# A change to a kernel

A Trainium2 kernel in raw Bass. Each change is traced through the code before it is run; then its result is given, and at the end why.

## The inputs

From the reference program:

~~~python
D_MODEL = 1024
BATCH = 1
SEQ = 256
DEPTH = 1
MOBA_HEADS = 8
MOBA_HEAD_DIM = 64
MOBA_BLOCK = 256
MOBA_TOPK = 3
MOBA_QCHUNK = 64
SWA_Q_HEADS = 8
SWA_KV_HEADS = 2
SWA_HEAD_DIM = 64
SWA_WINDOW = 128
SWA_BLOCK = 128
MEM_HEADS = 4
MEM_HEAD_DIM = 128
MEM_LEN = 256
NUM_BUCKETS = 32
MAX_EXACT = NUM_BUCKETS // 2
REL_MAX_DISTANCE = 128
N_SELF_HEADS = MOBA_HEADS + SWA_Q_HEADS
FFN_HIDDEN = 2816
CONV_WIDTH = 3
RMS_EPS = 1e-6
MOBA_W = MOBA_HEADS * MOBA_HEAD_DIM
SWA_QW = SWA_Q_HEADS * SWA_HEAD_DIM
SWA_KVW = SWA_KV_HEADS * SWA_HEAD_DIM
MEM_W = MEM_HEADS * MEM_HEAD_DIM
IN_SPLITS = (MOBA_W, MOBA_W, MOBA_W, SWA_QW, SWA_KVW, SWA_KVW, MEM_W, D_MODEL, D_MODEL, D_MODEL)
IN_WIDTH = 3 * MOBA_W + SWA_QW + 2 * SWA_KVW + MEM_W + 3 * D_MODEL
DEPTH_2 = 2
CTX_LEN = 256
GRID_W = 64
N_HEADS = 8
HEAD_DIM = 64
V_DIM = 2 * HEAD_DIM
QK_W = N_HEADS * 2 * HEAD_DIM
ATTN_WIDTH = N_HEADS * V_DIM
N_FGROUPS = 4
FGROUP_DIM = 128
FOURIER_WIDTH = N_FGROUPS * FGROUP_DIM
def setup_inputs(seed=0):
    out = dict(first_inputs(seed))
    for name, value in second_inputs(seed + 1).items():
        if name != "x":
            out[name + "_2"] = value
    return out
def setup_inputs(seed=0):
    import zlib
    import numpy as np
    out = dict(_drawn_inputs(seed))
    spreads = {}
    factors = {'ffn_conv_b': 3.426,
     'b_mod_2': 7.388,
     'b_gate_2': 27.836,
     'lam_params_2': 8.0,
     'subln_g_2': 5.131}
    for name, (base, spread) in spreads.items():
        noise = np.random.default_rng([zlib.crc32(name.encode()), seed]).standard_normal(out[name].shape)
        drawn = base * np.exp(spread * noise) if base else spread * noise
        out[name] = __import__('jax').numpy.asarray(drawn.astype(out[name].dtype))
    for name, factor in factors.items():
        out[name] = (out[name] * factor).astype(out[name].dtype)
    return out
~~~

## The kernel

This version passes the check below. Parts that the changes do not touch are left out, as marked.

~~~python
import math
from contextlib import ExitStack
import numpy as np
import concourse.bass as bass
from concourse import mybir
P = 128
D = 1024
KD = D // P
S = 256
T = 2 * S
F = 2816
KF = F // P
EPS = 1e-6
LAYERS = 2
# ... lines 15 to 19 left out
DOWN_KT = KF // 2
# ... lines 21 to 24 left out
CTX, LAT = 0, 1
ROWS = {}
ROW_TILES = [
# ... lines 28 to 65 left out
        at = C_DFT + 2 * HALF * tt
# ... lines 67 to 83 left out
class Plan:
    def __init__(self):
        self.total, self.before = {}, {}
    def add(self, step, **counts):
        self.before[step] = dict(self.total)
        for k, n in counts.items():
            self.total[k] = self.total.get(k, 0) + n
    def at(self, step, key):
# ... lines 92 to 98 stand in the diff
        self.per, self.bodies, self.gpb, self.banks = per, blocks // per, gpb, banks
        self.blocks, self.ring = blocks, ring
        self.first = plan.total.get("blk", 0)
# ... lines 102 to 108 left out
        self.shift, self.shift_halves = shift if shift else (None, 0)
# ... lines 110 to 112 left out
        self.acc, self.whole = acc, whole
        self.acc0, self.square0 = plan.total.get("acc", 0), plan.total.get("sqd", 0)
        counts = {f"b{b}": self.bodies * uses for b in banks if counted}
# ... lines 116 to 121 stand in the diff
        counts["mod_steps"] = PAIR_STEPS * self.n_pairs + KD * self.shift_halves
# ... lines 123 to 128 stand in the diff
            return []
        n = self.mod - (1 if isinstance(i, int) and self.mod == 2 and self.shift and i == self.bodies - 1 else 0)
        return [tuple(i * (self.mod * by) + (first + (m - self.skipped - self.mod * back) * by)
                      for first, by in ((self.first_pair, 1), (self.first_step, PAIR_STEPS)))
                for m in range(n)]
    def done(self, i, n):
        return self.g0 + self.gpb * self.per * i + n
# ... lines 136 to 152 left out
    def freed(self, i, c, t):
# ... lines 154 to 159 stand in the diff
    plan, gemms = Plan(), {}
    def gemm(name, src, blocks, per=2, kt=KD, cols=BLK, gpb=2, banks=(0, 1, 2, 3), **kinds):
        gemms[name] = Gemm(plan, name, src, blocks, per, kt, cols, gpb, banks, **kinds)
    def norm(name, kind, summed=False, halves=1):
        plan.add(name, sq=0 if summed else KD, sums=1 if summed else KD, diag=1, bc=1, xn=KD * halves, b4=1, **kind)
    def late_norm(name, passes=KD, halves=2):
        plan.add(name, sums=1, diag=1, bc=1, xn=KD * halves, b4=1, u=passes,
                 early=KD, free=KD - 1, scaled=2)
# ... lines 168 to 171 left out
    def pairs(w):
        return lambda j, c: w[:, bass.ds(j * BLK + c * F, BLK)].rearrange("(k p) n -> p k n", p=P)
    def down(w):
        return lambda j, c: w[c * DOWN_KT * P:(c + 1) * DOWN_KT * P, bass.ds(j * P, P)] \
            .rearrange("(k p) n -> p k n", p=P)
# ... lines 177 to 190 left out
    for n, w in enumerate(("w_branch_moba", "w_branch_swa", "w_branch_mem")):
        gemm(f"branch{n}", cols(a[w][0], 0), 4, kt=4, mod=1 if n > 0 else 0, mod_bodies=range(1), ring=4)
    for n in range(3):
        gemm(f"gates1_{n}", cols(w_in, 2816 + n * D), 4, mod=1, mod_bodies=range(2 if n < 2 else 1), counted=n < 2)
# ... lines 195 to 201 stand in the diff
    norm("n_ffn_post", TO_X, summed=True)
    for l in range(LAYERS):
        last = l == LAYERS - 1
        w = a["w_in_2"][l]
        halves = 1 if last else 2
# ... lines 207 to 215 left out
        first = late_norm(f"n1_{l}", passes=2 * KD // halves)
# ... lines 217 to 228 left out
        gemm(f"attn_out_{l}", cols(a["w_attn_out_2"][l], 0), 4, mod=0 if last else 1, counted=False)
        plan.add(f"mod_{l}2", turn=1, b7=1)
# ... lines 231 to 237 stand in the diff
             mod=0 if last else 2, acc=2, whole=not last, shift=None if last else (f"n0_{l + 1}", 2),
             ring=4 if last else 2)
# ... lines 240 to 245 left out
    for st in gemms.values():
# ... lines 247 to 249 left out
def two_blocks(nc, a, out):
    f32, f32r = mybir.dt.float32, mybir.dt.float32r
    ACT, ALU, AX = mybir.ActivationFunctionType, mybir.AluOpType, mybir.AxisListType
    plan, gemms = make_plan(a)
# ... lines 254 to 256 left out
    with ctx:
        def sb(name, shape, dt=f32, on=ctx):
            return on.enter_context(nc.sbuf_tensor(name, shape, dt))
        def sem(name):
            return ctx.enter_context(nc.semaphore(name))
        raw = [sb(f"raw{n}", [P, 2048]) for n in range(2)]
        w_hi = [sb(f"w_hi{n}", [P, 2048], f32r) for n in range(2)]
# ... lines 264 to 271 stand in the diff
        col = sb("col", [P, N_COLS])
# ... lines 273 to 278 left out
        mod_g = sb("mod_g", [P, 3, KD, 2])
        shift = sb("shift", [P, 2, 2])
# ... lines 281 to 289 left out
        work = sb("work", [P, 4, T], on=w0)
# ... lines 291 to 318 left out
        rows = sb("rows", [P, len(ROW_TILES), P], on=boot)
# ... lines 320 to 334 left out
        p_t = xn[:, :, :].rearrange("p s (k q) -> p s k q", k=2)
# ... lines 336 to 343 stand in the diff
        q2 = sb("q2", [P, KD, T], on=a2q)
        a2q.close()
        m_hi = sb("m_hi", [P, KD, T], f32r, on=a2)
# ... lines 347 to 374 left out
        bank = [ctx.enter_context(nc.psum_tensor(f"bank{b}", [P, 512], f32)) for b in range(8)]
        gathered = bank[6][:, :].rearrange("p (h n) -> p h n", h=2)
        def hidden(name):
            return (hid1_hi, hid1_lo) if name == f"up_{LAYERS - 1}1" else (hid2_hi, hid2_lo)
# ... lines 379 to 399 left out
        group_done = sem("group_done")
        taken = [sem(f"taken{b}") for b in range(8)]
# ... lines 402 to 428 left out
        u_ready = sem("u_ready")
# ... lines 430 to 435 stand in the diff
        hid_part = sem("hid_part")
# ... lines 437 to 491 left out
        def late_work(w):
            return lambda t: work[:, t, 0:w]
# ... lines 494 to 696 left out
        def _(act):
            table_calls = [0]
            load_rows(act, True)
            def hi_half(st, i, c, t):
                n, _ = st.loaded(i, c)
                act.activation(st.half(t, w_hi[(st.first + c) % 2]), st.half(t, raw_of(st, n)), ACT.Copy).then_inc(hi_ready, 1)
# ... lines 703 to 705 left out
            def split(s, halves=(0, 1)):
# ... lines 707 to 712 left out
                for t in halves:
                    if s >= 2:
                        old = [q for q in stream if q.first <= s - 2 < q.first + q.blocks][0]
                        q = s - 2 - old.first
                        whole = old.kt != st.kt or old.cols != st.cols
                        act.wait_ge(group_done, old.freed(q // old.per, q % old.per, 1 if whole else t))
                    hi_half(st, 0, s - st.first, t)
            def split_two_ahead(st, i, c, final, halves=(0, 1)):
                if final and c + 2 >= st.per:
                    return split(st.first + st.per * (st.bodies - 1) + c + 2, halves)
                block_loaded(st, i, c + 2)
                for t in halves:
                    act.wait_ge(group_done, st.freed(i, c, t))
                    hi_half(st, i, c + 2, t)
            def split_half(st, c, t):
# ... lines 728 to 734 stand in the diff
                        act.wait_ge(table_set, i + (table_calls[0] + 1))
                        act.activation(table_pick[:, 0:1], eps[0:1, 0:1], table).then_inc(table_set, 1)
                def body(i, final):
# ... lines 738 to 746 stand in the diff
                    first(st, lambda: pick_table(0))
                start = 0 if first is None else 1
                if unrolled or st.bodies - 1 == start + 1:
                    for i in range(start, st.bodies - 1):
                        body(i, False)
                elif st.bodies - 1 > start:
                    with act.Fori(start, st.bodies - 1) as i:
                        body(i, False)
# ... lines 755 to 761 stand in the diff
                act.activation(table_pick[:, 0:1], eps[0:1, 0:1], ACT.Sqrt).then_inc(table_set, 1)
                table_calls[0] += 1
                def tile(i, t, final):
                    n = i * tiles + t
# ... lines 766 to 771 stand in the diff
                    else:
                        act.wait_ge(acc_step, n + (st.acc0 + 1))
                        act.activation(bank[4][:, 0:w].rearrange("p (o t) -> p o t", o=1), src, ACT.Square).then_inc(square_done, 1)
                    if gain is not None:
                        act.activation(fin[:, at, :], src, ACT.Copy, scale=col[:, bass.ds(n + COL[gain], 1)]).then_inc(fin_ready, 1)
                    if nxt is None:
                        return
                    act.wait_ge(early_lo, n + (plan.at(nxt, "early") + 1))
# ... lines 780 to 788 left out
                def body(i, final):
# ... lines 790 to 792 left out
                    for c in range(st.per):
                        for t in range(2):
                            if final and beside is not None:
                                beside(c, t)
                            done = 2 * c + t if st.per == 2 else c // 2
                            due = st.per == 2 or (c % 2 == 1 and t == 1)
                            last = final and c == st.per - 1 and t == 1
# ... lines 800 to 901 left out
            def late_rows(dst, cols):
                def evac(st, t):
# ... lines 904 to 914 stand in the diff
            def token_sum(n, tt):
                act.activation(work[:, 2 * tt:2 * tt + 2, :].rearrange("p s t -> p (s t)"), tok[:, n, tt, :], ACT.Square,
                               accum_out=tok_sum[:, n, tt:tt + 1]).then_inc(tok_summed, 1)
            def token_root(dst, n, first, last):
                act.wait_ge(tok_summed, 2 * n + last)
                act.activation(dst, tok_sum[:, n, first:last], ACT.Sqrt, bias=eps[:, 0:1], scale=1.0 / D).then_inc(tok_root, 1)
# ... lines 921 to 1000 left out
            def out_hi1(n):
                rows, tile = out_place(n)
                act.wait_ge(o_done, n + 1)
                act.activation(o1_hi[rows, tile, :], bank[4 + n % 2][rows, 0:S], ACT.Copy).then_inc(o_part, 1)
# ... lines 1005 to 1013 left out
            def gates(w, bias=None):
                def evac(st, i, c):
                    for t in range(2):
                        b = 2 * c + t
                        act.wait_ge(group_done, st.done(i, b + 1))
# ... lines 1019 to 1025 left out
            squares("n_ffn", lambda k: x[:, k, S:T], lambda k: [(updated, k + 1)])
            mean_root("n_ffn", S, KD)
# ... lines 1028 to 1034 stand in the diff
                    b = 2 * c + t
                    act.activation(work[:, b, 0:S], bank[b][:, 0:S], ACT.Identity,
                                   bias=col[:, bass.ds(at + COL["conv_b"], 1)],
                                   scale=col[:, bass.ds(at + COL["conv_w2"], 1)]).then_inc(cv_first, 1)
                if c == 0:
                    act.wait_ge(hid_ready, i * 2 + 1)
# ... lines 1041 to 1052 stand in the diff
            for k in range(KD):
                act.wait_ge(xn_ready, plan.at("n0_0", "xn") + k + 1)
                act.activation(u_hi[:, k, S:T], normed(k)[:, 0:S], ACT.Identity, bias=mod[:, k, LAT:LAT + 1]).then_inc(u_part, 1)
            def layer(l):
                both, q_h, m_h = [CTX, LAT], halves_of(l, "q"), halves_of(l, "merge")
                wq, wm = S * len(q_h), S * len(m_h)
                base = KF * (1 + 2 * l)
# ... lines 1060 to 1121 left out
                def copy_pt(n):
                    h, half, qb = units[n]
                    kt = 4 if half == LAT else 2
# ... lines 1125 to 1158 left out
                        square_out(n - 3)
# ... lines 1160 to 1167 stand in the diff
                    rows_gemm(f"down_{l}1", x, m_h, f"n0_{l + 1}")
            for l in range(LAYERS):
# ... lines 1170 to 1177 left out
        def _(dve):
# ... lines 1179 to 1331 left out
            def gemm(name, evac=None, unrolled=False, first=None):
                st = gemms[name]
                if evac is None and not st.mod:
                    return
                def body(i, **final):
                    for pair, step in st.pairs(i):
                        mod_pair(st, pair, step)
                    if evac is not None:
                        evac(st, i, **final)
                if first is not None:
                    first(st)
                start = 0 if first is None else 1
                if unrolled or st.bodies <= 2:
                    for i in range(start, st.bodies):
                        body(i)
                else:
                    with dve.Fori(start, st.bodies) as i:
                        body(i)
            def rows_gemm(name, tile, beside=None):
                st = gemms[name]
                def body(i, final):
                    pairs = st.pairs(i)
                    if final and beside is not None:
                        beside()
                    for t in range(st.acc):
                        if st.per == 4:
                            for pair, step in pairs[t:t + 1]:
                                mod_pair(st, pair, step)
                        if final and st.whole and t == (0 if st.per == 2 and st.shift_halves == 2 else 1):
                            shift_products(st.shift)
                        tile(st, i, t, final)
                if st.bodies == 2:
                    body(0, False)
                else:
                    with dve.Fori(0, st.bodies - 1) as i:
                        body(i, False)
                body(st.bodies - 1, True)
# ... lines 1369 to 1476 left out
            def out1(n):
                rows, tile = out_place(n)
# ... lines 1479 to 1494 left out
            for n in range(2):
# ... lines 1496 to 1506 stand in the diff
            rows_gemm("w_out", copy_y(1))
            norm_x("n_mix_post", "g_mix_post")
            dve.wait_ge(updated, KD)
            norm_u("n_ffn", lambda k: x[:, k, S:T], "g_ffn_pre", S)
            def split_hidden(i, t, base, src, hi, lo):
# ... lines 1512 to 1520 stand in the diff
                                             work[:, b, 1:S], ALU.mult, ALU.add).then_inc(cv_mid, 1)
                    dve.wait_ge(cv_mid, i * 4 + (b + 1))
                    dve.scalar_tensor_tensor(work[:, b, 2:S], bank[b][:, 0:S - 2], col[:, bass.ds(at + COL["conv_w0"], 1)],
                                             work[:, b, 2:S], ALU.mult, ALU.add).then_inc(taken[b], 1)
                for t in range(2):
# ... lines 1526 to 1528 left out
                    dve.tensor_tensor(prod, prod, work[:, 2 + t, 0:S], ALU.mult).then_inc(hid_prod, 1)
# ... lines 1530 to 1533 left out
            def modulation(l, i):
# ... lines 1535 to 1541 left out
                ins.then_inc(taken[7], 1)
                dve.wait_ge(taken[7], plan.at(f"mod_{l}{i}", "b7") + 2)
# ... lines 1544 to 1554 stand in the diff
                        dve.wait_ge(hid_prod, i * 2 + (base + t + 1))
                        at = bass.ds(i * 2 + t, 1)
                        hi, lo = hidden(name)
                        split_hidden(i, t, base, prod.rearrange("p (o t) -> p o t", o=1), hi[:, at, 0:w], lo[:, at, 0:w])
                def first(st):
                    if st.late is None:
                        ada_norm("n0_0")
                    else:
# ... lines 1563 to 1569 stand in the diff
                    for h in halves:
                        lo = (h - halves[0]) * S
# ... lines 1572 to 1577 stand in the diff
                        early_rest(nxt, at, i * st.acc + t, bank[5])
                return tile
            def context_rows():
                x0, u0 = plan.at("ctx_norm", "xn"), plan.at("ctx_norm", "u")
                dve.wait_ge(bcast_done, plan.at("ctx_norm", "bc") + 1)
                for k in range(KD + 1):
                    if k < KD:
                        if k >= 2:
                            dve.wait_ge(u_ready, u0 + k - 1)
                        dve.scalar_tensor_tensor(normed(k)[:, 0:S], x[:, k, 0:S], mod_a[:, 0, k, CTX:CTX + 1], bank[5][:, 0:S],
                                                 ALU.mult, ALU.mult).then_inc(xn_ready, 1)
                    if k >= 1:
                        j = k - 1
                        dve.wait_ge(u_part, u0 + j + 1)
                        dve.scalar_tensor_tensor(u_lo[:, j, 0:S], normed(j)[:, 0:S], mod[:, j, CTX:CTX + 1],
                                                 u_hi[:, j, 0:S].bitcast(f32), ALU.add, ALU.subtract).then_inc(u_ready, 1)
            modulation(0, 0)
# ... lines 1595 to 1601 stand in the diff
                wq, wm, last = S * len(q_h), S * len(m_h), l == LAYERS - 1
                ffn(f"up_{l}0", KF * (1 + 2 * l), T)
# ... lines 1604 to 1612 left out
                def rotate(n):
# ... lines 1614 to 1617 left out
                    dve.tensor_tensor(tmp, tmp, sin, ALU.mult).then_inc(dve_step, 1)
# ... lines 1619 to 1622 left out
                def channels(n):
                    g, h = four_unit(l, n)
                    tmp = bank[6][:, 0:S]
                    hi, lo = yf_hi[:, g, h * S:(h + 1) * S], yf_lo[:, g, h * S:(h + 1) * S]
# ... lines 1627 to 1692 left out
                def merge(st, i):
                    for b in range(4):
                        j = 4 * i + b
                        n = 4 * KD + 3 * KD * l + 3 * j
                        m, hi, lo = bank[b][:, 0:wm], m_hi[:, j, span(m_h)], merged_lo(j)[:, span(m_h)]
                        dve.wait_ge(group_done, st.done(i, b + 1))
                        dve.scalar_tensor_tensor(m, attention_gate[:, j, span(m_h)], 1.0, m, ALU.add, ALU.mult).then_inc(merge_step, 1)
                        dve.wait_ge(merge_step, n + 1)
                        dve.tensor_tensor(m, fourier(j)[:, span(m_h)], m, ALU.add).then_inc(merge_step, 1)
                        dve.wait_ge(merge_step, n + 2)
                        dve.tensor_copy(hi, m).then_inc(merge_step, 1)
                        dve.wait_ge(merge_step, n + 3)
                        dve.tensor_tensor(lo, m, hi.bitcast(f32), ALU.subtract).then_inc(merged_ready, 1)
                gemm(f"attn_out_{l}", merge)
# ... lines 1707 to 1717 stand in the diff
            dve.reciprocal(rms[:, 1, 0:S // P], rms[:, 0, 0:S // P]).then_inc(diag_ready, 1)
            dve.wait_ge(diag_ready, plan.at("n_final", "diag") + 1)
            for n in DVE_CHUNKS:
                dve.wait_ge(boot_done, 18 + n // 2 + 1)
                dve.tensor_scalar(rows_out[:, n % 2, n // 2 * 512:(n // 2 + 1) * 512], bank[CHUNK_BANKS[n]][:, :],
                                  rms[:, 1, n % 2:n % 2 + 1], None, ALU.mult).then_inc(chunk_copied[n], 1)
        @block.tensor
        def _(pe):
            def claim(step, b, nth=0):
# ... lines 1727 to 1729 left out
            def three(dst, hi, lo, m_hi, m_lo, first, final, swap=False):
# ... lines 1731 to 1736 stand in the diff
            def modulate(l, i):
# ... lines 1738 to 1754 left out
            def gemm(name, block_of, ready=None, unrolled=False, late=None, final=None):
                st = gemms[name]
                def body(i, ready=None, begin=0):
                    for c in range(begin, st.per):
                        slot = (st.first + c) % 2
                        if ready is not None and c == begin:
                            block_of(st, i, c, slot, ready)
                        else:
                            block_of(st, i, c, slot)
                if late is not None:
                    late(st)
                    if st.late is not None:
                        body(0, ready, 1)
                    body(1)
                    if st.bodies > 2:
                        with pe.Fori(2, st.bodies) as i:
                            body(i)
                elif (st.shift or final is not None) and st.bodies > 2:
                    with pe.Fori(0, st.bodies - 1) as i:
                        body(i)
                    if final is not None:
                        final()
                    body(st.bodies - 1)
                elif unrolled or st.bodies == 1:
                    for i in range(st.bodies):
                        body(i, ready if i == 0 else None)
                elif ready is not None:
                    body(0, ready)
                    with pe.Fori(1, st.bodies) as i:
                        body(i)
                else:
                    with pe.Fori(0, st.bodies) as i:
# ... lines 1787 to 1796 stand in the diff
                        pe.wait_ge(lo_ready, st.parts(i, c, 1))
                        for t in range(2):
                            claim(st, i, 2 * c + t)
                        for k in range(st.kt):
                            ready(k, 0)
# ... lines 1802 to 1813 stand in the diff
                    for t in range(2):
                        pe.wait_ge(lo_ready, st.parts(i, c, t))
                        claim(st, i, 2 * c + t)
                        for k in range(st.kt):
                            ins = part(t, k)
                        ins.then_inc(group_done, 1)
                        if after is not None:
                            after((2 * i + c) * 2 + t)
                return block_of
            def hidden_tile(base):
                def claim(st, i, b):
                    if b < 2:
                        claim_tile(st, i, b)
                    else:
                        pe.wait_ge(hid_ready, i * 2 + (base + b - 2))
                return claim
            def merge_tile(n0):
                def claim(st, i, b):
# ... lines 1832 to 1836 left out
            def token_rows(t0, tiles, after=None):
                def block_of(st, i, c, slot):
                    pe.wait_ge(lo_ready, st.parts(i, c, 1))
                    for t in range(tiles):
# ... lines 1841 to 1848 left out
                        if t % 2 == 1:
                            ins.then_inc(group_done, 1)
# ... lines 1851 to 1859 stand in the diff
                    for k in range(DOWN_KT):
                        if k in (0, DOWN_HALF):
# ... lines 1862 to 1874 stand in the diff
                if not summed:
# ... lines 1876 to 1880 left out
                for n, part in enumerate(parts):
# ... lines 1882 to 1885 left out
                    else:
                        if n == 0:
                            pe.wait_ge(acc_step, plan.at(name, "acc") + 1)
# ... lines 1889 to 1895 left out
            def spread(name, w):
                pe.wait_ge(diag_ready, plan.at(name, "diag") + 1)
                claim(name, 5)
                for t in range(w // P):
                    ins = pe.transpose(bank[5][:, t * P:(t + 1) * P], rms[:, 1, t:t + 1].broadcast_to([P, P]), ident)
                ins.then_inc(bcast_done, 1)
            def late_block(name, cols, width, claim_of, after):
                e0 = plan.at(name, "early")
                def emit(st):
                    slot = st.first % 2
# ... lines 1906 to 1934 left out
            def u_tile(name):
                return lambda k, part: pe.wait_ge((u_part, u_ready)[part], plan.at(name, "u") + k + 1)
# ... lines 1937 to 2083 left out
            for n, units_done in enumerate((8, 16, 20)):
                pe.wait_ge(o_ready, units_done)
                gemm(f"branch{n}", features(lambda k, n=n: o1_hi[:, 4 * n + k, :], lambda k, n=n: o1_lo[:, 4 * n + k, :], S),
                     unrolled=True)
# ... lines 2088 to 2093 left out
            gemm("w_out", features(lambda k: o1_hi[:, k, :], lambda k: o1_lo[:, k, :], S), merged_tile(0))
            column_sums("n_mix_post", S)
# ... lines 2096 to 2104 stand in the diff
                    slot = (st.first + c) % 2
                    at = slice(k * BLK + t * P, k * BLK + (t + 1) * P)
                    return three(bank[2 * c + t][:, cols], w_hi[slot][:, at], w_lo[slot][:, at], u_hi[:, k, cols], u_lo[:, k, cols],
                                 k == 0, k == KD - 1)
                def latent(c, k):
                    for t in range(2):
                        ins = terms(c, t, k, slice(S, T))
                        if k == KD - 1:
                            ins.then_inc(group_done, 1)
# ... lines 2114 to 2139 left out
            def layer(l):
# ... lines 2141 to 2273 left out
                gemm(f"attn_out_{l}", features(lambda k: o2_hi[:, k, m_cols], lambda k: o2_lo[:, k, m_cols], wm,
                                               claim=merge_tile(KD * (1 + l))), head_ready, unrolled=True)
                pe.wait_ge(merged_ready, KD * (1 + l) + 6)
                modulate(l, 2)
# ... lines 2278 to 2288 stand in the diff
                    def with_rows(st, i, c, slot):
                        strips(st, i, c, slot)
# ... lines 2291 to 2328 left out
~~~

## The check

Each version is built for the chip and then run in the instruction-level simulator with its race detector on. The run must end, and the outputs must be finite and agree with the reference within bounds. A version can fail by a data race, a semaphore race, a deadlock, NaN or inf, wrong values, a read of memory that it has not written, or a refusal by the build. The simulator fills memory that was never written with NaN and refuses most reads of bytes that still belong to an earlier tile.

## Change 1, to the kernel above

~~~diff
--- before.py
+++ after.py
@@ -92,7 +92,7 @@
         return self.before[step].get(key, 0)
 class Gemm:
     def __init__(self, plan, name, src, blocks, per, kt, cols, gpb, banks, mod=0, mod_bodies=None, acc=0, whole=False,
-                 shift=None, token_major=False, counted=True, uses=1, late=None, ring=2):
+                 shift=None, token_major=False, counted=True, uses=1, late=None, ring=2, apart=0):
         self.token_major = token_major
         self.late = late
         self.name, self.src, self.kt, self.cols = name, src, kt, cols
@@ -116,6 +116,7 @@
         for n in range(blocks):
             key = f"raw{self.raw_slot(0, n)}"
             counts[key] = counts.get(key, 0) + 1
+        counts["apart"] = apart
         counts["pair_mod"] = self.n_pairs
         counts["turn"] = 1 if shift else 0
         counts["b7"] = 1 if shift else 0
@@ -123,6 +124,7 @@
         counts["sqd"] = acc * self.bodies
         counts["acc"] = acc * self.bodies - (0 if whole else 1) if acc else 0
         plan.add(name, blk=blocks, grp=blocks * gpb, **counts)
+        self.apart0 = plan.at(name, "apart")
         self.use0 = {b: plan.at(name, f"b{b}") for b in banks}
     def pairs(self, i, back=0):
         if isinstance(i, int) and i - back not in self.mod_bodies:
@@ -154,6 +156,11 @@
         return self.done(i, self.gpb * c + (self.gpb if self.token_major else t + 1))
     def parts(self, i, c, t):
         return i * (2 * self.per) + (2 * (self.first + c) + t + 1)
+    def summed(self, i, b):
+        late = 2 if self.late is not None else 0
+        return i * 4 + (self.apart0 + b + 1 - late)
+    def in_one(self, i, t):
+        return isinstance(i, int) and i == self.bodies - 1 and t == self.acc - 1
     def taken(self, i, bank):
         return self.use0[bank] + i + 1
 def make_plan(a):
@@ -195,7 +202,7 @@
     gemm("w_out", cols(a["w_out"][0], 0), 4, acc=4)
     norm("n_mix_post", TO_X, summed=True)
     norm("n_ffn", TO_U)
-    gemm("up1", pairs(a["w_ffn_up"][0]), 22)
+    gemm("up1", pairs(a["w_ffn_up"][0]), 22, apart=44)
     plan.add("mod_00", turn=1, b7=1)
     gemm("down1", down(a["w_ffn_down"][0]), 16, per=4, kt=DOWN_KT, cols=P, banks=(0, 1), acc=2, ring=4)
     plan.add("ctx_norm", diag=1, bc=1, xn=KD, u=KD)
@@ -231,7 +238,7 @@
         gemm(f"w_o_{l}", cols(a["w_o_2"][l], 0), 4, acc=4, whole=True, shift=(f"n2_{l}", halves))
         first = late_norm(f"n2_{l}", halves=halves)
         gemm(f"up_{l}1", pairs(a["ffn_w_in_2"][l, 1]), 22, mod=0 if last else 1, mod_bodies=range(1, 11),
-             banks=(0, 1), **first)
+             banks=(0, 1), apart=42 if last else 0, **first)
         if not last:
             plan.add(f"mod_{l + 1}0", turn=1, b7=1)
         gemm(f"down_{l}1", down(a["ffn_w_out_2"][l, 1]), 16, per=4, kt=DOWN_KT, cols=P, banks=(0, 1),
@@ -264,8 +271,8 @@
         w_lo = [sb(f"w_lo{n}", [P, 2048], f32r) for n in range(2)]
         mod_raw = [sb(f"mod_raw{n}", [P, KD // 2, 2 * P]) for n in range(2)]
         x = sb("x", [P, KD, T])
-        u_hi = sb("u_hi", [P, KD, T], f32r)
-        u_lo = sb("u_lo", [P, KD, T], f32r)
+        u_both = sb("u_both", [P, 2, KD, T], f32r)
+        u_hi, u_lo = u_both[:, 0, :, :], u_both[:, 1, :, :]
         const = sb("const", [P, N_CONST])
         ones = sb("ones", [P, P])
         eps = sb("eps", [P, 1])
@@ -336,8 +343,8 @@
         a1.close()
         h1 = ExitStack()
         sb("hid1_at_256", [P, 32], on=h1)
-        hid1_hi = sb("hid1_hi", [P, KF, S], f32r, on=h1)
-        hid1_lo = sb("hid1_lo", [P, KF, S], f32r, on=h1)
+        hid1_both = sb("hid1_both", [P, 2, KF, S], f32r, on=h1)
+        hid1_hi, hid1_lo = hid1_both[:, 0, :, :], hid1_both[:, 1, :, :]
         h1.close()
         a2 = ExitStack()
         a2q = ExitStack()
@@ -430,6 +437,10 @@
         updated = sem("updated")
         cv_first = sem("cv_first")
         cv_mid = sem("cv_mid")
+        apart_copied = sem("apart_copied")
+        apart_summed = sem("apart_summed")
+        row_copied = sem("row_copied")
+        half_added = sem("half_added")
         gelu_ready = sem("gelu_ready")
         table_set = sem("table_set")
         hid_prod = sem("hid_prod")
@@ -728,7 +739,10 @@
                 block_loaded(st, 0, c + 2)
                 act.wait_ge(group_done, st.freed(0, c, t))
                 hi_half(st, 0, c + 2, t)
-            def gemm(name, evac=None, unrolled=False, table=None, first=None):
+            def copy_half(st, i, b):
+                act.wait_ge(group_done, st.done(i, b + 1))
+                act.activation(work[:, b, S:T], bank[b][:, S:T], ACT.Copy).then_inc(apart_copied, 1)
+            def gemm(name, evac=None, unrolled=False, table=None, first=None, apart=False):
                 st = gemms[name]
                 def pick_table(i):
                     if table is not None:
@@ -738,9 +752,15 @@
                     pick_table(i)
                     for c in range(st.per):
                         evac_first = final and c == st.per - 1 or st.token_major
+                        if apart:
+                            for t in range(2):
+                                if not evac_first:
+                                    split_two_ahead(st, i, c, final, [t])
+                                copy_half(st, i, 2 * c + t)
                         if evac is not None and evac_first:
                             evac(st, i, c)
-                        split_two_ahead(st, i, c, final)
+                        if not apart or evac_first:
+                            split_two_ahead(st, i, c, final)
                         if evac is not None and not evac_first:
                             evac(st, i, c)
                 if first is not None:
@@ -755,7 +775,7 @@
                 body(st.bodies - 1, True)
                 if table is not None:
                     table_calls[0] += st.bodies
-            def rows_gemm(name, rows, halves, nxt=None, beside=None, gain=None):
+            def rows_gemm(name, rows, halves, nxt=None, beside=None, gain=None, apart=False):
                 st = gemms[name]
                 tiles = st.acc
                 act.wait_ge(table_set, table_calls[0] + 1)
@@ -766,6 +786,9 @@
                     at = bass.ds(n, 1)
                     w = S * len(halves)
                     src = rows[:, at, span(halves)] if rows is x else rows[:, at, :]
+                    if apart and not st.in_one(i, t):
+                        act.wait_ge(group_done, st.done(i, 4 * (t + 1)))
+                        act.activation(work[:, t, S:T], bank[t][:, S:T], ACT.Copy).then_inc(row_copied, 1)
                     act.wait_ge(taken[t], st.taken(i, t))
                     if final and t == tiles - 1 and not st.whole:
                         act.activation(xn[:, 1:2, 0:w], src, ACT.Square).then_inc(square_done, 1)
@@ -904,11 +927,13 @@
                     act.wait_ge(group_done, st.done(0, t + 1))
                     act.activation(dst[:, t, cols], bank[t][:, 0:cols.stop - cols.start], ACT.Copy).then_inc(taken[t], 1)
                 return evac
-            def silu_tiles(w, base):
+            def silu_tiles(w, base, apart=False):
                 def evac(st, i, c):
                     if c == 0:
                         for t in range(2):
                             act.wait_ge(group_done, st.done(i, t + 1))
+                            if apart:
+                                act.wait_ge(apart_summed, st.summed(i, t))
                             act.wait_ge(hid_prod, i * 2 + (base + t - 1))
                             act.activation(work[:, t, 0:w], bank[t][:, 0:w], ACT.Silu).then_inc(taken[t], 1)
                 return evac
@@ -1028,7 +1053,7 @@
             hi_tiles("n_ffn", S, S)
             def conv_tiles(st, i, c):
                 for t in range(2):
-                    act.wait_ge(group_done, st.done(i, 2 * c + t + 1))
+                    act.wait_ge(apart_summed, st.summed(i, 2 * c + t))
                     if c == 0:
                         act.wait_ge(gelu_ready, i * 2 + 1)
                     at = i * 2 + (c * KF + t)
@@ -1041,12 +1066,12 @@
                     for t in range(2):
                         act.wait_ge(taken[t], st.taken(i, t))
                         act.activation(bank[4 + t][:, 0:S], work[:, t, 0:S], ACT.Gelu_apprx_tanh).then_inc(gelu_ready, 1)
-            gemm("up1", conv_tiles, table=ACT.Gelu_apprx_tanh)
+            gemm("up1", conv_tiles, table=ACT.Gelu_apprx_tanh, apart=True)
             def context_rows(c, t):
                 for k in range(4 * c + 2 * t, 4 * c + 2 * t + 2 if c < 2 else 0):
                     act.wait_ge(xn_ready, plan.at("ctx_norm", "xn") + k + 1)
                     act.activation(u_hi[:, k, 0:S], normed(k)[:, 0:S], ACT.Identity, bias=mod[:, k, CTX:CTX + 1]).then_inc(u_part, 1)
-            rows_gemm("down1", y, [LAT], beside=context_rows)
+            rows_gemm("down1", y, [LAT], beside=context_rows, apart=True)
             mean_root("n_ffn_post", S, 1)
             squares("n0_0", lambda k: x[:, k, S:T], lambda k: [(updated, KD + k + 1)])
             mean_root("n0_0", S, KD)
@@ -1160,8 +1185,10 @@
                 gemm(f"attn_out_{l}")
                 rows_gemm(f"w_o_{l}", x, m_h, f"n2_{l}")
                 base = KF * (2 + 2 * l)
-                gemm(f"up_{l}1", silu_tiles(wm, base), table=ACT.Silu,
-                     first=late_first(f"n2_{l}", late_work(wm), ACT.Silu, wm, busy=base))
+                apart = l == LAYERS - 1
+                gemm(f"up_{l}1", silu_tiles(wm, base, apart), table=ACT.Silu, apart=apart,
+                     first=late_first(f"n2_{l}", late_work(wm), ACT.Silu, wm, busy=base,
+                                      evac=(lambda st, b: copy_half(st, 0, b)) if apart else None))
                 if l == LAYERS - 1:
                     rows_gemm(f"down_{l}1", x, m_h, gain="g_final")
                 else:
@@ -1496,11 +1523,16 @@
                 gemm(f"gates1_{n}", multiply_gates(first_branch(n), S, slice(0, S), 8 * n))
             gemm("gates1_2", merge_gates(first_branch(2), (first_branch(0), first_branch(1)), S, slice(0, S),
                                          o1_hi, o1_lo, 0, 16))
-            def copy_y(per):
+            def copy_y(per, apart=False):
                 def tile(st, i, t, final):
                     dve.wait_ge(group_done, st.done(i, per * (t + 1)))
                     at = y[:, bass.ds(i * st.acc + t, 1), :]
-                    dve.tensor_copy(at, bank[t][:, 0:S].rearrange("p (o t) -> p o t", o=1)).then_inc(taken[t], 1)
+                    product = bank[t][:, 0:S].rearrange("p (o t) -> p o t", o=1)
+                    if apart and not st.in_one(i, t):
+                        dve.wait_ge(row_copied, i * st.acc + (t + 1))
+                        dve.tensor_tensor(at, product, work[:, t:t + 1, S:T], ALU.add).then_inc(taken[t], 1)
+                    else:
+                        dve.tensor_copy(at, product).then_inc(taken[t], 1)
                     sum_squares(st, i, t, S, final)
                 return tile
             clear_sums()
@@ -1512,9 +1544,16 @@
                 dve.tensor_copy(hi, src).then_inc(hid_part, 1)
                 dve.wait_ge(hid_part, i * 2 + (base + t + 1))
                 dve.tensor_tensor(lo, src, hi.bitcast(f32), ALU.subtract).then_inc(hid_ready, 1)
+            def sum_half(st, i, b):
+                dve.wait_ge(apart_copied, st.summed(i, b))
+                both = bank[b][:, 0:S]
+                dve.tensor_tensor(both, both, work[:, b, S:T], ALU.add).then_inc(apart_summed, 1)
             def conv_ffn(st, i):
                 for b in range(4):
                     c, t = b // 2, b % 2
+                    if t == 0:
+                        sum_half(st, i, b)
+                        sum_half(st, i, b + 1)
                     at = i * 2 + (c * KF + t)
                     dve.wait_ge(cv_first, i * 4 + (b + 1))
                     dve.scalar_tensor_tensor(work[:, b, 1:S], bank[b][:, 0:S - 1], col[:, bass.ds(at + COL["conv_w1"], 1)],
@@ -1544,11 +1583,17 @@
                 for h in range(2):
                     dve.scalar_tensor_tensor(mod_a[:, i, :, h], m[:, KD:2 * KD, h], 1.0, col[:, g0:g0 + KD], ALU.add, ALU.mult)
                 link(dve.tensor_scalar(mod_g[:, i, :, :], m[:, 2 * KD:3 * KD, :], 0.5, None, ALU.mult))
-            def ffn(name, base, w):
+            def ffn(name, base, w, apart=False):
                 def body(st, i):
+                    if apart and not (isinstance(i, int) and i == 0):
+                        for t in range(2):
+                            sum_half(st, i, t)
                     dve.wait_ge(hid_ready, i * 2 + (base + 1))
                     for t in range(2):
                         dve.wait_ge(group_done, st.done(i, 3 + t))
+                        if apart:
+                            sum_half(st, i, 2 + t)
+                            dve.wait_ge(apart_summed, st.summed(i, 2 + t))
                         dve.wait_ge(taken[t], st.taken(i, t))
                         prod = bank[2 + t][:, 0:w]
                         dve.tensor_tensor(prod, prod, work[:, t, 0:w], ALU.mult).then_inc(hid_prod, 1)
@@ -1563,7 +1608,7 @@
                         late_norm(st.late, st, late_work(w))
                     body(st, 0)
                 gemm(name, body, first=first)
-            def residual(i_mod, halves, per, nxt=None):
+            def residual(i_mod, halves, per, nxt=None, apart=False):
                 def tile(st, i, t, final):
                     dve.wait_ge(group_done, st.done(i, per(t)))
                     at = bass.ds(i * st.acc + t, 1)
@@ -1572,6 +1617,11 @@
                         cols = x[:, at, h * S:(h + 1) * S]
                         ins = dve.scalar_tensor_tensor(cols, bank[t][:, lo:lo + S].rearrange("p (o t) -> p o t", o=1),
                                                        mod_g[:, i_mod, at, h], cols, ALU.mult, ALU.add)
+                        if apart and not st.in_one(i, t):
+                            ins.then_inc(half_added, 1)
+                            dve.wait_ge(half_added, i * st.acc + (t + 1))
+                            ins = dve.scalar_tensor_tensor(cols, bank[t][:, S:T].rearrange("p (o t) -> p o t", o=1),
+                                                           mod_g[:, i_mod, at, h], cols, ALU.mult, ALU.add)
                     ins.then_inc(taken[t], 1)
                     sum_squares(st, i, t, S * len(halves), final)
                     if nxt is not None:
@@ -1595,7 +1645,7 @@
             dve.wait_ge(tok_root, 4)
             dve.reciprocal(rms[:, 1, 0:S // P], ctx_rms[:, :]).then_inc(diag_ready, 1)
             clear_sums()
-            rows_gemm("down1", copy_y(4), context_rows)
+            rows_gemm("down1", copy_y(4, True), context_rows)
             norm_x("n_ffn_post", "g_ffn_post")
             def layer(l):
                 both, q_h, m_h = [CTX, LAT], halves_of(l, "q"), halves_of(l, "merge")
@@ -1707,11 +1757,11 @@
                 clear_sums()
                 modulation(l, 2)
                 rows_gemm(f"w_o_{l}", residual(1, m_h, lambda t: t + 1, f"n2_{l}"))
-                ffn(f"up_{l}1", KF * (2 + 2 * l), wm)
+                ffn(f"up_{l}1", KF * (2 + 2 * l), wm, last)
                 if not last:
                     modulation(l + 1, 0)
                 clear_sums()
-                rows_gemm(f"down_{l}1", residual(2, m_h, lambda t: 4 * t + 4, None if last else f"n0_{l + 1}"))
+                rows_gemm(f"down_{l}1", residual(2, m_h, lambda t: 4 * t + 4, None if last else f"n0_{l + 1}", last))
             for l in range(LAYERS):
                 layer(l)
             dve.wait_ge(taken[4], plan.at("n_final", "b4") + 1)
@@ -1731,6 +1781,14 @@
                 for n, (w, m) in enumerate(((hi, m_hi), (hi, m_lo), (lo, m_hi))):
                     s, v = (m, w) if swap else (w, m)
                     ins = pe.matmul(dst, s, v, start=first and n == 0, stop=final and n == 2)
+                return ins
+            def apart_three(b, hi, lo, both, first, final):
+                whole = bank[b][:, :].rearrange("p (s t) -> p s t", s=2)
+                if first:
+                    pe.matmul(whole, hi, both, start=True, stop=final)
+                ins = pe.matmul(bank[b][:, 0:S], lo, both[:, 0, :], start=False, stop=False)
+                if not first:
+                    ins = pe.matmul(whole, hi, both, start=False, stop=final)
                 return ins
             def gathered_free(step):
                 pe.wait_ge(mod_step, plan.at(step, "mod_steps"))
@@ -1787,10 +1845,12 @@
                         body(i)
             def claim_tile(st, i, b):
                 pe.wait_ge(taken[b], i + st.use0[b]) if st.use0[b] > 0 or not isinstance(i, int) else None
-            def features(m_hi, m_lo, width, after=None, claim=claim_tile):
+            def features(m_hi, m_lo, width, after=None, claim=claim_tile, both=None):
                 def block_of(st, i, c, slot, ready=None):
                     def part(t, k):
                         at = slice(k * BLK + t * P, k * BLK + (t + 1) * P)
+                        if both is not None:
+                            return apart_three(2 * c + t, w_hi[slot][:, at], w_lo[slot][:, at], both(k), k == 0, k == st.kt - 1)
                         return three(bank[2 * c + t][:, 0:width], w_hi[slot][:, at], w_lo[slot][:, at], m_hi(k), m_lo(k),
                                      k == 0, k == st.kt - 1)
                     if ready is not None:
@@ -1802,12 +1862,14 @@
                             for t in range(2):
                                 w = slice(k * BLK + t * P, k * BLK + (t + 1) * P)
                                 pe.matmul(bank[2 * c + t][:, 0:width], w_hi[slot][:, w], m_hi(k), start=k == 0, stop=False)
-                                pe.matmul(bank[2 * c + t][:, 0:width], w_lo[slot][:, w], m_hi(k), start=False, stop=False)
+                                pe.matmul(bank[2 * c + t][:, 0:width], w_lo[slot][:, w], m_hi(k), start=False,
+                                          stop=both is not None and k == st.kt - 1)
                             ready(k, 1)
                             for t in range(2):
                                 w = slice(k * BLK + t * P, k * BLK + (t + 1) * P)
-                                ins = pe.matmul(bank[2 * c + t][:, 0:width], w_hi[slot][:, w], m_lo(k), start=False,
-                                                stop=k == st.kt - 1)
+                                low = slice(0, width) if both is None else slice(S, T)
+                                ins = pe.matmul(bank[2 * c + t][:, low], w_hi[slot][:, w], m_lo(k),
+                                                start=False, stop=k == st.kt - 1, skip_group_check=both is not None)
                                 if k == st.kt - 1:
                                     ins.then_inc(group_done, 1)
                         return
@@ -1851,9 +1913,10 @@
                         if after is not None:
                             after((2 * i + c) * tiles + t)
                 return block_of
-            def down_strips(h_hi, h_lo, w, base):
+            def down_strips(h_hi, h_lo, w, base, both=None):
                 def block_of(st, i, c, slot):
                     b, part = c // 2, c % 2
+                    apart = both is not None and not st.in_one(i, b)
                     pe.wait_ge(hid_ready, base + (part + 1) * DOWN_KT + 1)
                     if part == 0:
                         claim_tile(st, i, b)
@@ -1862,13 +1925,18 @@
                             pe.wait_ge(lo_ready, st.parts(i, c, k // DOWN_HALF))
                         at = slice(k * P, (k + 1) * P)
                         kk = part * DOWN_KT + k
-                        ins = three(bank[b][:, 0:w], w_hi[slot][:, at], w_lo[slot][:, at], h_hi[:, kk, 0:w], h_lo[:, kk, 0:w],
-                                    kk == 0, kk == KF - 1)
+                        if apart:
+                            ins = apart_three(b, w_hi[slot][:, at], w_lo[slot][:, at], both[:, :, kk, :], kk == 0, kk == KF - 1)
+                        else:
+                            ins = three(bank[b][:, 0:w], w_hi[slot][:, at], w_lo[slot][:, at], h_hi[:, kk, 0:w], h_lo[:, kk, 0:w],
+                                        kk == 0, kk == KF - 1)
                         if k in (DOWN_HALF - 1, DOWN_KT - 1):
                             ins.then_inc(group_done, 1)
                 return block_of
             def u_of(cols):
                 return (lambda k: u_hi[:, k, cols]), (lambda k: u_lo[:, k, cols])
+            def both_of(cols):
+                return lambda k: u_both[:, :, k, cols]
             def column_sums(name, w, summed=True, tiles=range(KD)):
                 if tiles.start == 0:
                     claim(name, 4)
@@ -2096,9 +2164,9 @@
             spread("n_mix_post", S)
             column_sums("n_ffn", S, False)
             spread("n_ffn", S)
-            gemm("up1", features(*u_of(x_cols), S), u_tile("n_ffn"))
+            gemm("up1", features(*u_of(x_cols), S, both=both_of(x_cols)), u_tile("n_ffn"))
             modulate(0, 0)
-            gemm("down1", down_strips(hid1_hi, hid1_lo, S, 0), final=lambda: spread("ctx_norm", S))
+            gemm("down1", down_strips(hid1_hi, hid1_lo, S, 0, hid1_both), final=lambda: spread("ctx_norm", S))
             pe.wait_ge(u_ready, plan.at("ctx_norm", "u") + KD)
             def halves_apart(st):
                 def terms(c, t, k, cols):
@@ -2278,11 +2346,11 @@
                 gemm(f"w_o_{l}", features(lambda k: m_hi[:, k, m_cols], lambda k: merged_lo(k)[:, m_cols], wm),
                      merged_tile(KD * (1 + l)))
                 claim_of = hidden_tile(KF * (2 + 2 * l))
-                gemm(f"up_{l}1", features(*u_of(m_cols), wm, claim=claim_of), u_tile(n2),
+                gemm(f"up_{l}1", features(*u_of(m_cols), wm, claim=claim_of, both=both_of(m_cols) if wm == S else None), u_tile(n2),
                      late=late_block(n2, m_cols, wm, claim_of, norm_beside(n2, wm, wm)))
                 if l < LAYERS - 1:
                     modulate(l + 1, 0)
-                strips = down_strips(*hidden(f"up_{l}1"), wm, KF * (2 + 2 * l))
+                strips = down_strips(*hidden(f"up_{l}1"), wm, KF * (2 + 2 * l), hid1_both if wm == S else None)
                 if l < LAYERS - 1:
                     gemm(f"down_{l}1", strips)
                 else:
~~~

### Trace

1. Hunks in order.
- `Gemm` gains `apart`, an `"apart"` plan count, `apart0`, and the methods `summed` and `in_one`.
- `up1` gets `apart=44`; `up_11` gets `apart=42`.
- `u_hi`, `u_lo` become slices of `u_both`; `hid1_hi`, `hid1_lo` become slices of `hid1_both`.
- Four semaphores are added: `apart_copied`, `apart_summed`, `row_copied`, `half_added`.
- ACT: `copy_half` moves `bank[b][:, S:T]` to `work[:, b, S:T]`; `gemm`, `rows_gemm`, `silu_tiles`, `conv_tiles` and the `late_first` call change.
- DVE: `sum_half`, `copy_y`, `conv_ffn`, `ffn` and `residual` change.
- PE: `apart_three`, `features`, `down_strips` and `both_of` change, and their calls for `up1`, `down1`, `up_11`, `down_11`.

2. Is the arithmetic complete? `apart_three` sends `both`, [P, 2, 256], with `hi` to the whole bank viewed [P, 2, 256]: hi·hi in columns 0–255, hi·lo in 256–511. `lo` times `both[:, 0, :]` is added to 0–255. The halves sum to the three products of `three`. At k=0 the whole-bank matmul with `start=True` comes first; at the last k the whole-bank one closes with `stop=final`. The output is 512 fp32, exactly one bank and the moving limit.

3. Ready path of `up1`, body 0, c=0. At k=0 the start covers columns 0–255 only, and the lo part goes to S:T with `start=False`. Could that add to stale data? The Trainium skill's PSUM page says the first matmul's clear covers the whole 2 KiB bank on the quadrants written. So S:T bits are clear, k=0 overwrites, k≥1 adds. The start for each bank precedes the S:T matmul in the same k, and matmuls complete in order. `skip_group_check` is set on the half that has no start of its own. c=1 takes the `part` path after all eight `u_ready` waits.

4. Operands and space. u: 2·8·512·4 = 32768 bytes, as two tensors before. hid1: 2·22·256·4 = 45056, also unchanged. The outer moving steps are 4096 and 5632 elements, inside 16 bits, and partitions stay in dim 0. `sum_half` and `copy_y` read one PSUM and one SBUF tensor, so the limit of one PSUM tensor input holds.

5. Counts for `up1`: 11 bodies, `apart0`=0, `summed(i,b)` = 4i+b+1. ACT copies banks 0,1,2,3 in order, so bank 0 of body 0 is 1, bank 2 of body 5 is 23, bank 3 of body 10 is 44. `sum_half` increments in the same order. Each semaphore has one incrementing engine.

6. `up1` order. ACT: splits and copies 0,1, then `conv_tiles` c=0 waits `apart_summed` 1 and 2. DVE: sums 0,1, then waits `cv_first`. ACT c=1 copies 2,3; DVE reaches those sums after conv 0,1. Is there a cycle in the last body? There `split` may wait for both tiles of c=0 (`whole`) before `copy_half` of bank 0. PE reaches bank 1's group without that copy, so it clears. With c=1 final, copies precede `evac`, and the splits follow.

7. Overwrite of `work[:, b, S:T]`: the copy of body i+1 waits `group_done` of a bank that PE claimed through `taken[b]`. That increment follows `cv_mid`, `cv_first`, and ACT's `apart_summed` wait, so the earlier sum has landed. The same chain keeps PE, ACT and DVE off one bank together. `conv_tiles` lost its `group_done` wait, but `apart_summed` comes after `apart_copied`, which comes after `group_done`.

8. `up_11`: `apart0`=44, late offset 2. The late block takes c=0 of body 0 and its printed head is unchanged, so banks 0,1 there stay in one half. `body(0, ready, 1)` takes c=1 with the ready path, so banks 2,3 are apart. Copies are 2 + 10·4 = 42, matching the plan. `summed(0,2)` = 45, `summed(0,3)` = 46, `summed(1,0)` = 47, `summed(10,3)` = 86 = 44+42. DVE skips the first sums only for int i=0, and its loop starts at 1.

9. Does `late_first` call `evac(st, b)` with 2 and 3 only? Its body is left out. The companion `late_rows` returns `evac(st, t)` with the same arity, and the offset of 2 fits banks 2 and 3. This stays open but shows no fault.

10. `up_11` order, i≥1. ACT copies 0,1, then Silu waits `apart_summed`; DVE sums 0,1 before its `hid_ready` wait. ACT then copies 2,3; DVE sums 2, waits for it, multiplies. For bank 2 reuse, `hidden_tile` waits `hid_ready` ≥ 2i+88, with the standing offset of one the other waits show (`base + 1`), which means tile 0 of body i−1 is split. Silu's bank is released after the sum. No cycle appears.

11. `down1`: 16/4 = 4 bodies, 8 tiles. ACT waits `done(i, 4*(t+1))`, copies, increments `row_copied`; DVE waits 2i+t+1 and adds. First trip 1, middle (2,0) 5, last apart (3,0) 7. Tile (3,1) is `in_one`. PE has `final=`, so body 3 is a Python int; DVE and ACT call their last body with an int too. All three agree. In the last body DVE's `context_rows` waits for `u_part` from ACT's `context_rows` at c=0,1, issued before ACT's tile 0; no wait runs backwards. The next copy into `work[:, t, S:T]` follows `taken[t]`.

12. `down_11`: `residual` has one half (LAT) at last. The first product increments `half_added`; the second waits 2i+t+1 before reading `cols` again, which closes the same-engine read after write. `taken[t]` moves to the second one. The final tile is skipped by `in_one`.

13. Does PE see the last body of `down_11` as an int? Its `gemm` call is left out. If all bodies ran in one `Fori`, `in_one` would be false on PE and the last tile's S:T would be dropped. The closing branch wraps `strips` in `with_rows`, which treats the output rows specially, so an int last body (`final` or `unrolled`) is likely. The printed lines do not decide it.

14. Does `work[:, 2:4, S:T]` hold something else live in `up_11`? `work` sits on `w0`, whose later tenants are left out. `up1` already uses `work[:, 2:4, 0:S]`, and rows 0,1 serve `up_11`. `token_sum` writes those columns from ACT, and ACT waits for `tok_summed` in `token_root`, before any `copy_half`. Nothing printed conflicts.

15. Weighing. No printed line gives a fault: the sums are complete, counts match 44, 42 and 7, and every new reader waits on its writer. The riskiest new access is the S:T matmul with `start=False`, closed by the whole-bank clear of `start=k == 0`. Residual doubt lies in the unseen `late_first` and the `down_11` call. The forecast is a pass.

Verdict before the run: it passes the check (chance of passing: 77 in 100).

### Result

The version passed the check. It also gave the right result on a Trainium2 chip.

## Why change 1 passed

A near version deadlocked:

~~~text
DeadlockException: Deadlock detected!
simulate(): machine quiescent with 38 timeline(s) still parked — deadlock:
  core 0 I-10602: parked on SemWait { wait: SyncWait { sync_type: semaphore, id: 155, ant_name: Some("apart_summed"), wait_mode: sem_ge_imm, wait_value: Some(52), wait_reg: None }, receive_overhead_ns: 11 }
  core 0 I-1986: parked on SemWait { wait: SyncWait { sync_type: semaphore, id: 104, ant_name: Some("hi_ready"), wait_mode: sem_ge_reg, wait_value: None, wait_reg: Some("Pool_tmp_1983") }, receive_overhead_ns: 35 }
[cut]
~~~

From that version to this one:

~~~diff
--- before.py
+++ after.py
@@ -205,5 +205,5 @@
     gemm("up1", pairs(a["w_ffn_up"][0]), 22, apart=44)
     plan.add("mod_00", turn=1, b7=1)
-    gemm("down1", down(a["w_ffn_down"][0]), 16, per=4, kt=DOWN_KT, cols=P, banks=(0, 1), acc=2, ring=4, apart=7)
+    gemm("down1", down(a["w_ffn_down"][0]), 16, per=4, kt=DOWN_KT, cols=P, banks=(0, 1), acc=2, ring=4)
     plan.add("ctx_norm", diag=1, bc=1, xn=KD, u=KD)
     norm("n_ffn_post", TO_X, summed=True)
@@ -440,4 +440,5 @@
         apart_copied = sem("apart_copied")
         apart_summed = sem("apart_summed")
+        row_copied = sem("row_copied")
         half_added = sem("half_added")
         gelu_ready = sem("gelu_ready")
@@ -788,5 +789,5 @@
                     if apart and not st.in_one(i, t):
                         act.wait_ge(group_done, st.done(i, 4 * (t + 1)))
-                        act.activation(work[:, t, S:T], bank[t][:, S:T], ACT.Copy).then_inc(apart_copied, 1)
+                        act.activation(work[:, t, S:T], bank[t][:, S:T], ACT.Copy).then_inc(row_copied, 1)
                     act.wait_ge(taken[t], st.taken(i, t))
                     if final and t == tiles - 1 and not st.whole:
@@ -1529,5 +1530,5 @@
                     product = bank[t][:, 0:S].rearrange("p (o t) -> p o t", o=1)
                     if apart and not st.in_one(i, t):
-                        dve.wait_ge(apart_copied, i * st.acc + (st.apart0 + t + 1))
+                        dve.wait_ge(row_copied, i * st.acc + (t + 1))
                         dve.tensor_tensor(at, product, work[:, t:t + 1, S:T], ALU.add).then_inc(taken[t], 1)
                     else:
~~~

The easiest place to break is the shared counter behind `summed(self, i, b)`. One formula, `i * 4 + (self.apart0 + b + 1 - late)`, serves waits on two semaphores: `apart_copied` in `sum_half`, and `apart_summed` in `conv_tiles`, `silu_tiles` and `ffn`. By the code it is right only if both have risen by the plan's `"apart"` total before a gemm begins.

Here only `up1` (44) and `up_11` (42) plan that key, and both raise the two semaphores once per bank. `up_11` has `apart0` = 44, so its first wait, `summed(0, 2)`, is 44 + 3 − 2 = 45, and the first sum of bank 2 gives 45. `down1` copies 7 tiles but adds them inside `copy_y`, with no `apart_summed` increment. It counts on its own `row_copied`, waited as `i * st.acc + (t + 1)`, 1 to 7.

The near version put those 7 copies on `apart_copied` and planned `apart=7`. `up_11` then got `apart0` = 51. The copies matched, 51 + 1 = 52, but `apart_summed` stood at 45 when `dve.wait_ge(apart_summed, st.summed(i, 2 + t))` asked for 52. The message prints that 52; I-10602 is likely this wait. The `hi_ready` wait is likely a consequence. The near version on a chip: not run.

The trace in hindsight. Steps 5, 8 and 11 decided it. Step 8 set `apart0`=44 and recounted 45, 46, 47 and 86. Step 11 kept `down1`'s seven copies on `row_copied`. The trace did not say outright that two semaphores share `summed`, and it ranked the S:T matmul as riskiest; its counts still close the point. Steps 9, 13 and 14 rested on left-out lines (`late_first`, the `down_11` call, the tenants of `w0`), and so did step 11's claim that ACT's last body is an int, since the end of ACT's `rows_gemm` is not printed. The pass, with a right result on the chip, settles these doubts for this version.

To carry over. When one formula on a planned count gives the wait values of two semaphores, check that every step adding to that count raises both by the same amount, or give the step that raises only one its own semaphore.
